# A change to a kernel

A Trainium2 kernel in raw Bass for eight cores. Each change is traced through the code before it is run; then its result is given, and at the end why.

## The inputs

From the reference program:

~~~python
D_MODEL = 1024
BATCH = 8
SEQ = 8192
DEPTH = 2
DEC_BATCH = 8
DEC_SEQ = 64
CHUNK = 64
N_META = 16
N_MIXERS = 2
N_GDN_LAYERS = (DEPTH + 1) // 2
N_RWKV_LAYERS = DEPTH // 2
EPS = 1e-6
D_FF = -(-8 * D_MODEL // (3 * 256)) * 256
GDN_HEADS = 8
GDN_DK = 128
GDN_DV = 128
GDN_KDIM = GDN_HEADS * GDN_DK
GDN_VDIM = GDN_HEADS * GDN_DV
GDN_QKV = 2 * GDN_KDIM + GDN_VDIM
GDN_IN = GDN_QKV + GDN_VDIM + 2 * GDN_HEADS
CONV_W = 4
RWKV_N = 64
RWKV_HEADS = D_MODEL // RWKV_N
D_DECAY_LORA = max(32, int(round(1.8 * D_MODEL ** 0.5 / 32)) * 32)
D_AAA_LORA = max(32, int(round(1.8 * D_MODEL ** 0.5 / 32)) * 32)
D_GATE_LORA = max(32, int(round(0.6 * D_MODEL ** 0.8 / 32)) * 32)
N_MU = 6
GN_EPS = 64e-5
def setup_inputs(seed: int = 0) -> dict:
    key = jax.random.key(seed)
    keys = jax.random.split(key, 48)
    it = iter(range(48))
    def nrm(shape, scale):
        return jax.random.normal(keys[next(it)], shape, jnp.float32) * scale
    def uni(shape, lo, hi):
        return jax.random.uniform(keys[next(it)], shape, jnp.float32, lo, hi)
    NG, NR, D = N_GDN_LAYERS, N_RWKV_LAYERS, D_MODEL
    dt = jnp.exp(uni((NG, GDN_HEADS), math.log(1e-3), math.log(1e-1)))
    return {
        'x_prompt': nrm((BATCH, SEQ, D), 1.0),
        'x_sample': nrm((DEC_BATCH, DEC_SEQ, D), 1.0),
        'cache_gdn_conv': nrm((NG, DEC_BATCH, CONV_W - 1, GDN_QKV), 1.0),
        'state_gdn': nrm((NG, DEC_BATCH, GDN_HEADS, GDN_DK, GDN_DV), 0.1),
        'cache_rwkv_shift': nrm((NR, DEC_BATCH, 1, D), 1.0),
        'state_rwkv': nrm((NR, DEC_BATCH, RWKV_HEADS, RWKV_N, RWKV_N), 0.1),
        'meta_tokens': nrm((N_META, D), 1.0),
        'norm_mix': 1.0 + nrm((DEPTH, D), 0.02),
        'norm_ffn': 1.0 + nrm((DEPTH, D), 0.02),
        'norm_final': 1.0 + nrm((D,), 0.02),
        'gdn_w_in': nrm((NG, D, GDN_IN), D ** -0.5),
        'gdn_conv_w': nrm((NG, CONV_W, GDN_QKV), CONV_W ** -0.5),
        'gdn_a_log': jnp.log(uni((NG, GDN_HEADS), 1.0, 16.0)),
        'gdn_dt_bias': dt + jnp.log(-jnp.expm1(-dt)),
        'gdn_o_norm': 1.0 + nrm((NG, GDN_DV), 0.02),
        'gdn_w_out': nrm((NG, GDN_VDIM, D), GDN_VDIM ** -0.5),
        'rwkv_mu': uni((NR, N_MU, D), 0.0, 1.0),
        'rwkv_w0': uni((NR, D), -5.5, -0.5),
        'rwkv_w1': nrm((NR, D, D_DECAY_LORA), D ** -0.5),
        'rwkv_w2': nrm((NR, D_DECAY_LORA, D), 0.1 * D_DECAY_LORA ** -0.5),
        'rwkv_a0': nrm((NR, D), 0.1),
        'rwkv_a1': nrm((NR, D, D_AAA_LORA), D ** -0.5),
        'rwkv_a2': nrm((NR, D_AAA_LORA, D), 0.1 * D_AAA_LORA ** -0.5),
        'rwkv_g1': nrm((NR, D, D_GATE_LORA), D ** -0.5),
        'rwkv_g2': nrm((NR, D_GATE_LORA, D), D_GATE_LORA ** -0.5),
        'rwkv_k_k': 0.85 + nrm((NR, D), 0.02),
        'rwkv_k_a': 1.0 + nrm((NR, D), 0.02),
        'rwkv_r_k': nrm((NR, RWKV_HEADS, RWKV_N), 0.1),
        'rwkv_w_r': nrm((NR, D, D), D ** -0.5),
        'rwkv_w_k': nrm((NR, D, D), D ** -0.5),
        'rwkv_w_v': nrm((NR, D, D), D ** -0.5),
        'rwkv_w_o': nrm((NR, D, D), D ** -0.5),
        'rwkv_ln_w': 1.0 + nrm((NR, D), 0.02),
        'rwkv_ln_b': nrm((NR, D), 0.02),
        'ffn_w_gate': nrm((DEPTH, D, D_FF), D ** -0.5),
        'ffn_w_up': nrm((DEPTH, D, D_FF), D ** -0.5),
        'ffn_w_down': nrm((DEPTH, D_FF, D), D_FF ** -0.5),
    }
~~~

## The kernel

This version passes the check below. Parts that the changes do not touch are left out, as marked.

~~~python
import math
from contextlib import ExitStack
import numpy as np
import concourse.bass as bass
import concourse.mybir as mybir
from concourse.bass_utils import run_bass_kernel_spmd
F32 = mybir.dt.float32
BF16 = mybir.dt.bfloat16
AF = mybir.ActivationFunctionType
ALU = mybir.AluOpType
D = 1024
SEQ = 8192
NMETA = 16
TP = SEQ + NMETA
DEC = 64
NROWS = TP + DEC
DFF = 2816
NFC = DFF // 128
GIN = 4112
EPS = 1e-6
GN_EPS = 64e-5
NEG = -1.0e5
ENGS = ("pe", "act", "dve", "pool", "sp")
DBG_A = False
DBG_B = False
class Reg:
    __slots__ = ("name", "w", "r", "psum")
    def __init__(self, name, psum=False):
        self.name = name
        self.w = None
        self.r = []
        self.psum = psum
class Prog:
    def __init__(self, sems):
        self.free_sems = list(sems)
        self.q = {e: [] for e in ENGS}
        self.cnt = {e: 0 for e in ENGS}
        self.esem = {e: self.free_sems.pop() for e in ENGS}
        self.waited = {e: {} for e in ENGS}
        self.dsem = {}
    def _waits(self, eng, deps):
        best = {}
        for (sk, sem, val) in deps:
            if sk == "pe" and eng == "pe":
                continue
            if self.waited[eng].get(sk, 0) >= val:
                continue
            if best.get(sk, (None, 0))[1] < val:
                best[sk] = (sem, val)
        out = []
        for sk, (sem, val) in best.items():
            self.waited[eng][sk] = val
            out.append((sem, val))
        return out
    def op(self, eng, fn, reads=(), writes=(), dma=None, skip_waw=False):
        deps = []
        for b in list(reads) + ([] if skip_waw else list(writes)):
            if b.w is not None:
                deps.append(b.w)
        for b in writes:
            deps.extend(b.r)
        for b in reads:
            if b.psum:
                deps.extend(ev_ for ev_ in b.r if ev_[0] != eng)
        waits = self._waits(eng, deps)
        if dma is None:
            self.cnt[eng] += 1
            ev = (eng, self.esem[eng], self.cnt[eng])
            inc = (self.esem[eng], 1)
        else:
            if dma not in self.dsem:
                self.dsem[dma] = [self.free_sems.pop(), 0]
            ent = self.dsem[dma]
            ent[1] += 16
            ev = ("d:" + dma, ent[0], ent[1])
            inc = (ent[0], 16)
        self.q[eng].append((waits, fn, inc))
        for b in writes:
            b.w = ev
            b.r = []
        for b in reads:
            if b not in writes:
                b.r.append(ev)
        return ev
    def barrier(self):
        evs = [(e, self.esem[e], self.cnt[e]) for e in ENGS if self.cnt[e] > 0]
        evs += [("d:" + k, v[0], v[1]) for k, v in self.dsem.items() if v[1] > 0]
        for e in ENGS:
            ws = []
            for (sk, sem, val) in evs:
                if sk == e:
                    continue
                if self.waited[e].get(sk, 0) >= val:
                    continue
                self.waited[e][sk] = val
                ws.append((sem, val))
            if ws:
                self.q[e].append((ws, None, None))
    def replay(self, eng, e):
        for (waits, fn, inc) in self.q[eng]:
            for (sem, val) in waits:
                e.wait_ge(sem, val)
            if fn is not None:
                ins = fn(e)
                ins.then_inc(inc[0], inc[1])
class Arena:
    def __init__(self, ap, nwords):
        self.ap = ap
        self.n = nwords
        self.off = 0
    def alloc(self, shape, dtype):
        free = 1
        for s in shape[1:]:
            free *= s
        words = free if dtype == F32 else (free + 1) // 2
        words = (words + 7) // 8 * 8
        assert self.off + words <= self.n, f"arena overflow {self.off}+{words}>{self.n}"
        v = self.ap[:, self.off:self.off + words]
        self.off += words
        if dtype != F32:
            v = v.bitcast(dtype)
        v = v[:, 0:free]
        if len(shape) == 3:
            v = v.rearrange("p (a b) -> p a b", a=shape[1], b=shape[2])
        elif len(shape) == 4:
            v = v.rearrange("p (a b c) -> p a b c", a=shape[1], b=shape[2], c=shape[3])
        return v
def build_program(SEQ=SEQ, phases=(1, 2, 3, 4)):
    TP = SEQ + NMETA
    NROWS = TP + DEC
    nc = bass.Bass("TRN2", target_bir_lowering=False)
    def din(name, shape):
        return nc.dram_tensor(name, list(shape), F32, kind="ExternalInput").ap()
    def dout(name, shape):
        return nc.dram_tensor(name, list(shape), F32, kind="ExternalOutput").ap()
# ... lines 136 to 178 left out
    hs = [nc.dram_tensor(f"hscr{i}", [NROWS, D], F32, kind="Internal").ap() for i in range(3)]
    tiles = [("p", 0, NMETA, ("meta", 0))]
# ... lines 181 to 183 left out
    with ExitStack() as es:
        sems = [es.enter_context(nc.semaphore(f"sm{i}")) for i in range(100)]
        P = Prog(sems)
        NW = 53100
        arena_t = es.enter_context(nc.sbuf_tensor("arena", [128, NW], F32))
        A = Arena(arena_t[:], NW)
        psf = [es.enter_context(nc.psum_tensor(f"ps{i}", [128, 512], F32)) for i in range(8)]
        psr = [Reg(f"ps{i}", psum=True) for i in range(8)]
        pcount = [0]
        def bank():
            i = pcount[0] % 8
            pcount[0] += 1
            return psf[i][:], psr[i]
        def bankb(b):
            return b.bitcast(BF16)
        rr = [0]
        def ev2():
            rr[0] += 1
            return "act" if rr[0] % 2 else "dve"
        def mm(out, lhsT, rhs, start, stop, reads, writes):
            P.op("pe", lambda e: e.matmul(out, lhsT, rhs, start=start, stop=stop), reads, writes)
        def tr(out, in_, ident, reads, writes):
            P.op("pe", lambda e: e.transpose(out, in_, ident), reads, writes)
        def act(out, in_, func, reads, writes, bias=None, scale=None, accum_out=None):
            kw = {}
            if bias is not None:
                kw["bias"] = bias
            if scale is not None:
                kw["scale"] = scale
            if accum_out is not None:
                kw["accum_out"] = accum_out
            P.op("act", lambda e: e.activation(out, in_, func, **kw), reads, writes)
        def tt(eng, out, in0, in1, op, reads, writes):
            P.op(eng, lambda e: e.tensor_tensor(out, in0, in1, op), reads, writes)
        def ts(eng, out, in0, s1, op0, reads, writes, s2=None, op1=None):
            if op1 is None:
                P.op(eng, lambda e: e.tensor_scalar(out, in0, s1, None, op0), reads, writes)
            else:
                P.op(eng, lambda e: e.tensor_scalar(out, in0, s1, s2, op0, op1), reads, writes)
        def stt(out, in0, scalar, in1, op0, op1, reads, writes):
            P.op("dve", lambda e: e.scalar_tensor_tensor(out, in0, scalar, in1, op0, op1), reads, writes)
        def cp(eng, out, in_, reads, writes):
            if eng == "act":
                P.op("act", lambda e: e.copy(out, in_), reads, writes)
            else:
                P.op(eng, lambda e: e.tensor_copy(out, in_), reads, writes)
        def recip(out, in_, reads, writes):
            P.op("dve", lambda e: e.reciprocal(out, in_), reads, writes)
        def memset(eng, ap, val, writes):
            P.op(eng, lambda e: e.memset(ap, val), (), writes)
        def dma(eng, out, in_, reads, writes, key, skip_waw=False, **kw):
            P.op(eng, lambda e: e.dma_start(out=out, in_=in_, **kw), reads, writes, dma=key, skip_waw=skip_waw)
        Rc = Reg("consts")
        ident_f = A.alloc([128, 128], F32)
        ident_b = A.alloc([128, 128], BF16)
        ones_f = A.alloc([128, 128], F32)
        ones_b = A.alloc([128, 128], BF16)
        zeros_f = A.alloc([128, 128], F32)
        imask_u = A.alloc([128, 128], F32)
        smask_u = A.alloc([128, 128], F32)
        smask_l = A.alloc([128, 128], F32)
        bdmask = A.alloc([128, 128], F32)
        offmask = A.alloc([128, 128], F32)
        negmask = A.alloc([128, 128], F32)
        eps_t = A.alloc([128, 4], F32)
        memset("pool", ones_f, 1.0, [Rc])
        memset("pool", zeros_f, 0.0, [Rc])
        memset("pool", eps_t[:, 0:1], EPS, [Rc])
        memset("pool", eps_t[:, 1:2], 1.0, [Rc])
        memset("pool", eps_t[:, 2:3], GN_EPS, [Rc])
        memset("pool", eps_t[:, 3:4], 0.0, [Rc])
        def asel(out, in_, cmp_op, fill, base, cm, step):
            P.op("pool", lambda e: e.affine_select(out, in_, [[step, 128]], cmp_op, fill,
                                                   base=base, channel_multiplier=cm), [Rc], [Rc])
        asel(imask_u, ones_f, ALU.is_ge, 0.0, 0, -1, 1)
        asel(smask_u, ones_f, ALU.is_gt, 0.0, 0, -1, 1)
        asel(smask_l, ones_f, ALU.is_gt, 0.0, 0, 1, -1)
        asel(ident_f, ones_f, ALU.is_equal, 0.0, 0, -1, 1)
        asel(negmask, zeros_f, ALU.is_ge, NEG, 0, -1, 1)
        cp("pool", bdmask, smask_u, [Rc], [Rc])
        memset("pool", bdmask[0:64, 64:128], 0.0, [Rc])
        memset("pool", offmask, 0.0, [Rc])
        memset("pool", offmask[0:64, 64:128], 1.0, [Rc])
        cp("pool", ident_b, ident_f, [Rc], [Rc])
        cp("pool", ones_b, ones_f, [Rc], [Rc])
        persist_off = A.off
        def load_w(dst, src, K, key, reg):
            for kc in range(K):
                dma("pool", dst[:, kc, :], src[kc * 128:(kc + 1) * 128, :], [], [reg], key,
                    skip_waw=(kc > 0), max_dma_last_dim=4096)
        def load_featmajor(dst, src_vec, C, stage, stage_reg, dst_reg, key):
            dma("sp", stage[0:C, 0:128], src_vec.rearrange("(c p) -> c p", p=128), [], [stage_reg], key)
            b, br = bank()
            tr(b[:, 0:C], stage[0:C, 0:128], ident_f[0:C, 0:C], [stage_reg, Rc], [br])
            cp("dve", dst, b[:, 0:C], [br], [dst_reg])
        def rmsnorm_T(xt, Rx, n, gfm, Rg, hn, Rhn, hnT, RhnT, small, Rsm, junk, Rjunk):
            act(junk[:n, :], xt[:n, :], AF.Square, [Rx], [Rjunk, Rsm], accum_out=small[:n, 0:1])
            act(small[:n, 1:2], small[:n, 0:1], AF.Ln, [Rsm, Rc], [Rsm], bias=eps_t[:n, 0:1], scale=1.0 / D)
            act(small[:n, 2:3], small[:n, 1:2], AF.Exp, [Rsm], [Rsm], scale=-0.5)
            ts("dve", hn[:n, :], xt[:n, :], small[:n, 2:3], ALU.mult, [Rx, Rsm], [Rhn])
            b, br = bank()
            bb = bankb(b).rearrange("p (a b) -> p a b", a=8, b=128)
            for kc in range(8):
                tr(bb[:, kc, :n], hn[:n, kc * 128:(kc + 1) * 128], ident_b[:n, :n], [Rhn, Rc], [br])
            for kc in range(8):
                eng = ev2()
                if eng == "act":
                    act(hnT[:, kc, :n], bb[:, kc, :n], AF.Copy, [br, Rg], [RhnT], scale=gfm[:, kc:kc + 1])
                else:
                    ts("dve", hnT[:, kc, :n], bb[:, kc, :n], gfm[:, kc:kc + 1], ALU.mult, [br, Rg], [RhnT])
        def neumann_gen(Bsrc, BTsrc, RB, RBT, n, nf, PR, RPR, PT, RPT, G, res, psum_acc=False):
            cur = 0
            tt("pool", PR[0][:n, :, 1, :n], Bsrc, ident_f[:n, :n].unsqueeze(1).to_broadcast([n, G, n]), ALU.add,
               [RB, Rc], [RPR[0]])
            Pk = Bsrc
            PTk = BTsrc
            RPk, RPTk = RB, RBT
            Rk = PR[0][:n, :, 1, :n]
            RRk = RPR[0]
            for k in range(0, nf):
                last = (k == nf - 1)
                if k == 0:
                    if nf == 1:
                        break
                    nxt = 1 - cur
                    b1, b1r = bank()
                    b2, b2r = bank()
                    v1 = b1.rearrange("p (g c) -> p g c", g=4, c=128)
                    v2 = b2.rearrange("p (g c) -> p g c", g=4, c=128)
                    for hh in range(G):
                        mm(v1[:n, hh, :n], PTk[:, hh, :], Pk[:, hh, :], True, True, [RPk, RPTk], [b1r])
                        mm(v2[:n, hh, :n], Pk[:, hh, :], PTk[:, hh, :], True, True, [RPk, RPTk], [b2r])
                    cp("act", PR[nxt][:n, :, 0, :n], v1[:n, 0:G, :n], [b1r], [RPR[nxt]])
                    cp("dve", PT[nxt][:n, :, :n], v2[:n, 0:G, :n], [b2r], [RPT[nxt]])
                    cp("pool", PR[nxt][:n, :, 1, :n], Rk, [RRk], [RPR[nxt]])
# ... lines 319 to 327 left out
                if not last:
# ... lines 329 to 334 left out
                    for hh in range(G):
# ... lines 336 to 343 left out
                        if psum_acc:
                            mm(tgt[:n, hh % 2, 1, :n], ident_b[:n, :n], PR[cur][:n, hh, 1, :n], False, True,
                               [Rc, RRk], [tgr])
                        mm(vc[:n, hh, :n], Pk[:, hh, :], PTk[:, hh, :], True, True, [RPk, RPTk], [bcr])
                    for (vv, vr, h0) in ((va, bar, 0), (vb, bbr, 2)):
# ... lines 349 to 354 left out
                        else:
                            tt("dve", PR[nxt][:n, h0:h0 + gcount, 1, :n], vv[:n, 0:gcount, 1, :n],
                               PR[cur][:n, h0:h0 + gcount, 1, :n], ALU.add, [vr, RPR[cur]], [RPR[nxt]])
                    cp("act", PT[nxt][:n, :, :n], vc[:n, 0:G, :n], [bcr], [RPT[nxt]])
                else:
                    ba, bar = bank()
                    va = ba.rearrange("p (g c) -> p g c", g=4, c=128)
                    for hh in range(G):
                        mm(va[:n, hh, :n], PTk[:, hh, :], PR[cur][:n, hh, 1, :n], True, not psum_acc, [RPTk, RRk], [bar])
                        if psum_acc:
                            mm(va[:n, hh, :n], ident_b[:n, :n], PR[cur][:n, hh, 1, :n], False, True, [Rc, RRk], [bar])
                    if psum_acc:
                        cp("act", PR[nxt][:n, :, 1, :n], va[:n, 0:G, :n], [bar], [RPR[nxt]])
                    else:
                        tt("dve", PR[nxt][:n, :, 1, :n], va[:n, 0:G, :n], PR[cur][:n, :, 1, :n], ALU.add,
                           [bar, RPR[cur]], [RPR[nxt]])
                cur = nxt
# ... lines 372 to 378 left out
        def neumann(Bsrc, BTsrc, RB, RBT, n, nf, PR, RPR, PT, RPT, G):
            res = []
            for _ in neumann_gen(Bsrc, BTsrc, RB, RBT, n, nf, PR, RPR, PT, RPT, G, res):
                pass
            return res[0]
        def phase_gdn():
            A.off = persist_off
            Rw = Reg("w_in")
            Rwo = Reg("w_out")
# ... lines 388 to 401 left out
            b, br = bank()
            tr(b[:, 0:96], stage[0:96, :], ident_f[0:96, 0:96], [Rst, Rc], [br])
            cp("dve", cw, b[:, 0:96], [br], [Rcw])
            for idx in range(96):
                ts("pool" if idx % 2 else "dve", diag[:, idx, :], ident_f, cw[:, idx:idx + 1],
                   ALU.mult, [Rc, Rcw], [Rdiag])
            prm = A.alloc([128, 32], F32)
            Rprm = Reg("prm")
            dma("sp", prm[:, 0:8], gdn_a_log.partition_broadcast(128), [], [Rprm], "prm")
            dma("sp", prm[:, 8:16], gdn_dt_bias.partition_broadcast(128), [], [Rprm], "prm2")
            act(prm[:, 0:8], prm[:, 0:8], AF.Exp, [Rprm], [Rprm])
            ts("dve", prm[:, 0:8], prm[:, 0:8], -1.0, ALU.mult, [Rprm], [Rprm])
            onb = A.alloc([128, 128], F32)
            Ronb = Reg("onb")
# ... lines 416 to 453 left out
            ET = A.alloc([128, 8, 128], F32)
            RET = [Reg(f"ET{i}") for i in range(4)]
# ... lines 456 to 459 left out
            NSETS = 2
            NACT = NSETS
            SETS = []
            for si in range(NSETS):
                PRs = [A.alloc([128, 2, 2, 128], F32) for _ in range(2)]
                PTs = [A.alloc([128, 2, 128], F32) for _ in range(2)]
                SETS.append(dict(PR=PRs, RPR=[Reg(f"gPR{si}a"), Reg(f"gPR{si}b")], PT=PTs,
                                 RPT=[Reg(f"gPT{si}a"), Reg(f"gPT{si}b")],
                                 B0=A.alloc([128, 2, 128], F32), RB0=Reg(f"gB0{si}"),
                                 B0T=A.alloc([128, 2, 128], F32), RB0T=Reg(f"gB0T{si}"),
                                 tmpA=A.alloc([128, 2, 128], F32), RtmpA=Reg(f"gtmpA{si}"),
# ... lines 471 to 478 left out
            S = A.alloc([128, 8, 128], F32)
            RS = [Reg(f"S{i}") for i in range(4)]
# ... lines 481 to 484 left out
            def load_x(ti):
                seq, row0, n, (kind, k) = tiles[ti]
                slot = ti % 2
                if kind == "meta":
                    src = meta_tokens
                elif kind == "x":
                    src = x_prompt[k * 128:(k + 1) * 128, :]
                else:
                    src = x_sample
                dma("sp", xt[slot][:n, :], src, [], [Rxt[slot]], f"xt{slot}")
            ext = {"g": None, "done": None}
            def step_ext():
                if ext["g"] is not None:
                    try:
                        next(ext["g"])
                    except StopIteration:
                        ext["g"] = None
                        if ext["done"] is not None:
                            ext["done"]()
                            ext["done"] = None
            def drain_ext():
                while ext["g"] is not None:
                    step_ext()
            def head(ti):
                seq, row0, n, (kind, k) = tiles[ti]
                slot = ti % 2
                x_ = xt[slot]
# ... lines 512 to 515 left out
                zs, Rzs = zss[ti % 2], Rzss[ti % 2]
                if first and seq == "p":
                    memset("pool", S, 0.0, RS)
                    memset("pool", Sb, 0.0, RSb)
                    memset("pool", pre[:, :, 0:3], 0.0, Rpre)
                elif first:
# ... lines 522 to 525 left out
                    else:
                        dma("sp", stage[0:72, :], cache_gdn_conv.rearrange("r (c p) -> (r c) p", p=128), [], [Rst], "st")
                        b, br = bank()
                        mm(b[:, 0:72], stage[0:72, :], ident_f[0:72, 0:72], True, True, [Rst, Rc], [br])
                        cp("dve", pre[:, :, 0:3], b[:, 0:72].rearrange("p (r c) -> p c r", r=3, c=24), [br], Rpre)
                else:
# ... lines 532 to 547 left out
                if lastt and not DBG_A:
                    b, br = bank()
                    mm(b[0:72, 0:128], nbT.rearrange("p r c -> p (r c)"), ident_f, True, True, [RnbT, Rc], [br])
                    cp("dve", stage[0:72, :], b[0:72, 0:128], [br], [Rst])
                    dma("sp", o_gdn_conv[seq].rearrange("r (c p) -> (r c) p", p=128), stage[0:72, :], [Rst], [], "nb3" + seq)
                for s in range(2):
                    b, br = bank()
# ... lines 555 to 562 left out
                act(gs[:n, 0:8], b[:n, 8:16], AF.Sigmoid, [br], [Rgs])
                ts("dve", gs[:n, 8:16], gs[:n, 0:8], -1.0, ALU.mult, [Rgs], [Rgs])
                tt("dve", gs[:n, 16:24], b[:n, 0:8], prm[:n, 8:16], ALU.add, [br, Rprm], [Rgs])
                yield
                stt(gs[:n, 24:32], gs[:n, 16:24], -1.0, gs[:n, 16:24], ALU.mult, ALU.max, [Rgs], [Rgs])
                act(gs[:n, 24:32], gs[:n, 24:32], AF.Exp, [Rgs], [Rgs], scale=-1.0)
                act(gs[:n, 24:32], gs[:n, 24:32], AF.Ln, [Rgs, Rc], [Rgs], bias=eps_t[:n, 1:2])
                stt(gs[:n, 16:24], gs[:n, 16:24], 0.0, gs[:n, 24:32], ALU.max, ALU.add, [Rgs], [Rgs])
                tt("dve", gs[:n, 16:24], gs[:n, 16:24], prm[:n, 0:8], ALU.mult, [Rgs, Rprm], [Rgs])
                yield
# ... lines 573 to 575 left out
                cp("dve", gs[:n, 32:40], b[:n, 0:8], [br], [Rgs])
                act(gs[:n, 40:48], b[:n, 0:8], AF.Exp, [br], [Rgs])
                cp("dve", gs[:, 48:56], b[:, 8:16], [br], [Rgs])
                act(gs[:, 56:64], b[:, 8:16], AF.Exp, [br], [Rgs])
                tt("dve", gs[:n, 64:72], gs[:n, 48:56], gs[:n, 32:40], ALU.subtract, [Rgs], [Rgs])
                act(gs[:n, 64:72], gs[:n, 64:72], AF.Exp, [Rgs], [Rgs])
                yield
            def mid(ti):
                seq, row0, n, (kind, k) = tiles[ti]
                slot = ti % 2
                x_ = xt[slot]
# ... lines 587 to 592 left out
                def cd_gen():
                    for half in range(2):
                        for g4 in (half, 2 + half, 4 + half):
# ... lines 596 to 604 left out
                            if g4 < 4:
# ... lines 606 to 611 left out
                                else:
                                    for j in range(4):
                                        mm(b2v[:, j, :n], ones_b, sq[0][:, j, :n], True, True, [Rc, Rsq[0]], [b2r])
                                act(tmp2[sl][:, :, :n], b2v[:, :, :n], AF.Ln, [b2r, Rc], [Rtmp2[sl]], bias=eps_t[:, 0:1])
                                act(tmp2[sl][:, :, :n], tmp2[sl][:, :, :n], AF.Exp, [Rtmp2[sl]], [Rtmp2[sl]], scale=-0.5)
                                if g4 < 2:
                                    stt(qkn[:, g4 * 4:(g4 + 1) * 4, :n], tmpc[sl][:, :, :n], 128.0 ** -0.5, tmp2[sl][:, :, :n],
                                        ALU.mult, ALU.mult, [Rtmpc[sl], Rtmp2[sl]], [Rqkn[g4]])
                                else:
# ... lines 621 to 626 left out
                        b, br = bank()
                        bb = bankb(b).rearrange("p (a b) -> p a b", a=8, b=128)
                        for hh in range(4):
                            tr(bb[:n, hh, :], qkn[:, 8 + half * 4 + hh, :n], ident_b, [Rqkn[2 + half], Rc], [br])
                        bV2, bV2r = bank()
                        bbv = bankb(bV2).rearrange("p (a b) -> p a b", a=8, b=128)
                        for hh in range(4):
                            tr(bbv[:n, hh, :], vT[:, half * 4 + hh, :n], ident_b, [RvT[half], Rc], [bV2r])
                        tt("dve", kG[:n, hs_, :], bb[:n, 0:4, :], gs[:n, 40 + half * 4:44 + half * 4].unsqueeze(2).to_broadcast([n, 4, 128]),
                           ALU.mult, [br, Rgs], [Rktok[half]])
                        tt("dve", kd[:n, hs_, :], bb[:n, 0:4, :], gs[:n, 64 + half * 4:68 + half * 4].unsqueeze(2).to_broadcast([n, 4, 128]),
                           ALU.mult, [br, Rgs], [Rktok[half]])
                        cp("act", vtok[:n, hs_, :], bbv[:n, 0:4, :], [bV2r], [Rktok[half]])
                        yield half
                def f_gen(p, S_):
                    h0 = p * 2
                    half = p // 2
                    PR, RPR, PT, RPT = S_["PR"], S_["RPR"], S_["PT"], S_["RPT"]
                    B0, RB0, B0T, RB0T = S_["B0"], S_["RB0"], S_["B0T"], S_["RB0T"]
                    tmpA, RtmpA, OffT, ROff, tmpE, RtmpE = S_["tmpA"], S_["RtmpA"], S_["OffT"], S_["ROff"], S_["tmpE"], S_["RtmpE"]
                    Rq, Rk_ = Rqkn[half], Rqkn[2 + half]
                    bG, bGr = bank()
                    vG = bG.rearrange("p (g c) -> p g c", g=4, c=128)
                    for hh in range(2):
                        h = h0 + hh
                        mm(vG[:, hh, :n], gs[:n, 16 + h:17 + h].to_broadcast([n, 128]), imask_u[:n, :n], True, True,
                           [Rgs, Rc], [bGr])
                    for hh in range(2):
                        h = h0 + hh
                        stt(ET[:n, h, :n], vG[:n, hh, :n], gs[:n, 32 + h:33 + h], negmask[:n, :n], ALU.subtract, ALU.add,
                            [bGr, Rgs, Rc], [RET[p]])
                    act(ET[:n, h0:h0 + 2, :n], ET[:n, h0:h0 + 2, :n], AF.Exp, [RET[p]], [RET[p]])
                    act(tmpE[:, :, :n], vG[:, 0:2, :n], AF.Exp, [bGr], [RtmpE])
                    tt("pool", qgT[:, h0:h0 + 2, :n], qkn[:, h0:h0 + 2, :n], tmpE[:, :, :n], ALU.mult, [Rq, RtmpE], [RqgT[p]])
                    yield
                    bK, bKr = bank()
                    vK = bK.rearrange("p (g c) -> p g c", g=4, c=128)
                    for hh in range(2):
                        h = h0 + hh
                        mm(vK[:n, hh, :n], qkn[:, 8 + h, :n], qkn[:, 8 + h, :n], True, True, [Rk_], [bKr])
                        mm(vK[:n, 2 + hh, :n], qkn[:, 8 + h, :n], qkn[:, h, :n], True, True, [Rk_, Rq], [bKr])
                    for hh in range(2):
                        h = h0 + hh
                        stt(tmpA[:n, hh, :n], vK[:n, hh, :n], gs[:n, 8 + h:9 + h], ET[:n, h, :n], ALU.mult, ALU.mult,
                            [bKr, Rgs, RET[p]], [RtmpA])
                    tt("dve", qkT[:n, h0:h0 + 2, :n], vK[:n, 2:4, :n], ET[:n, h0:h0 + 2, :n], ALU.mult, [bKr, RET[p]], [RqkT[p]])
                    tt("pool", B0[:n, :, :n], tmpA[:n, :, :n], bdmask[:n, :n].unsqueeze(1).to_broadcast([n, 2, n]), ALU.mult,
                       [RtmpA, Rc], [RB0])
                    if n == 128:
                        tt("pool", OffT[:n, :, :n], tmpA[:n, :, :n], offmask[:n, :n].unsqueeze(1).to_broadcast([n, 2, n]), ALU.mult,
                           [RtmpA, Rc], [ROff])
                    yield
                    bT, bTr = bank()
                    vT_ = bT.rearrange("p (g c) -> p g c", g=4, c=128)
                    for hh in range(2):
                        mm(vT_[:n, hh, :n], B0[:n, hh, :n], ident_f[:n, :n], True, True, [RB0, Rc], [bTr])
                    cp("act", B0T[:n, :, :n], vT_[:n, 0:2, :n], [bTr], [RB0T])
                    yield
                    res = []
                    for _ in neumann_gen(B0[:n, :, :n], B0T[:n, :, :n], RB0, RB0T, n, nf, PR, RPR, PT, RPT, 2, res):
                        yield
                    Rfin, RRfin = res[0]
                    if n == 128:
                        Dm, RDm = PT[0], RPT[0]
                        T1, RT1 = PT[1], RPT[1]
                        T1T, RT1T = tmpA, RtmpA
                        b1, b1r = bank()
                        v1 = b1.rearrange("p (g c) -> p g c", g=4, c=128)
                        for hh in range(2):
                            mm(v1[:, hh, :], Rfin[:, hh, :], ident_f, True, True, [RRfin, Rc], [b1r])
                        cp("act", Dm, v1[:, 0:2, :], [b1r], [RDm])
                        yield
                        b2, b2r = bank()
                        v2 = b2.rearrange("p (g c) -> p g c", g=4, c=128)
                        for hh in range(2):
                            mm(v2[:, hh, :], Dm[:, hh, :], OffT[:, hh, :], True, True, [RDm, ROff], [b2r])
                        cp("dve", T1, v2[:, 0:2, :], [b2r], [RT1])
                        yield
                        b3, b3r = bank()
                        v3 = b3.rearrange("p (g c) -> p g c", g=4, c=128)
                        for hh in range(2):
                            mm(v3[:, hh, :], T1[:, hh, :], ident_f, True, True, [RT1, Rc], [b3r])
                        cp("act", T1T, v3[:, 0:2, :], [b3r], [RT1T])
                        yield
                        b4, b4r = bank()
                        v4 = b4.rearrange("p (g c) -> p g c", g=4, c=128)
                        for hh in range(2):
                            mm(v4[:, hh, :], T1T[:, hh, :], Rfin[:, hh, :], True, True, [RT1T, RRfin], [b4r])
                        tt("dve", MinvT[:, h0:h0 + 2, :], v4[:, 0:2, :], Rfin, ALU.add, [b4r, RRfin], [RMinv[p]])
                    else:
                        cp("dve", MinvT[:n, h0:h0 + 2, :n], Rfin, [RRfin], [RMinv[p]])
                    yield
                    bW, bWr = bank()
                    vW = bW.rearrange("p (g c) -> p g c", g=4, c=128)
                    for hh in range(2):
                        h = h0 + hh
                        mm(vW[:, hh, :n], kG[:n, h, :], MinvT[:n, h, :n], True, True, [Rktok[half], RMinv[p]], [bWr])
                    ts("dve", nsolw[:, h0:h0 + 2, :n], vW[:, 0:2, :n], -1.0, ALU.mult, [bWr], [Rnsolw[p]])
                    yield
                    bV, bVr = bank()
                    vV = bV.rearrange("p (g c) -> p g c", g=4, c=128)
                    for hh in range(2):
                        h = h0 + hh
                        mm(vV[:n, hh, :], MinvT[:n, h, :n], vtok[:n, h, :], True, False, [RMinv[p], Rktok[half]], [bVr])
                        mm(vV[:n, hh, :], nsolw[:, h, :n], Sb[:, h, :], False, True, [Rnsolw[p], RSb[p]], [bVr])
                    tt("dve", vnew[:n, h0:h0 + 2, :], vV[:n, 0:2, :],
                       gs[:n, h0:h0 + 2].unsqueeze(2).to_broadcast([n, 2, 128]), ALU.mult, [bVr, Rgs], [Rvnew[p]])
                    yield
                    drain_ext()
                    bO, bOr = bank()
                    vO = bO.rearrange("p (g c) -> p g c", g=4, c=128)
                    for hh in range(2):
                        h = h0 + hh
                        mm(vO[:n, hh, :], qgT[:, h, :n], Sb[:, h, :], True, False, [RqgT[p], RSb[p]], [bOr])
                        mm(vO[:n, hh, :], qkT[:n, h, :n], vnew[:n, h, :], False, True, [RqkT[p], Rvnew[p]], [bOr])
                    cp("act", o[:n, h0 * 128:(h0 + 2) * 128], bO[:n, 0:256], [bOr], [Ro[p]])
                    bS, bSr = bank()
                    vS = bS.rearrange("p (g c) -> p g c", g=4, c=128)
                    for hh in range(2):
                        h = h0 + hh
                        mm(vS[:, hh, :], kd[:n, h, :], vnew[:n, h, :], True, True, [Rktok[half], Rvnew[p]], [bSr])
                    for hh in range(2):
                        h = h0 + hh
                        stt(S[:, h, :], S[:, h, :], gs[:, 56 + h:57 + h], vS[:, hh, :], ALU.mult, ALU.add,
                            [RS[p], Rgs, bSr], [RS[p]])
                    cp("pool", Sb[:, h0:h0 + 2, :], S[:, h0:h0 + 2, :], [RS[p]], [RSb[p]])
                cg = cd_gen()
# ... lines 754 to 757 left out
                while cd_alive or active or next_p < 4:
                    if cd_alive:
                        try:
                            r = next(cg)
                            if r is not None:
                                ready.add(r)
                        except StopIteration:
                            cd_alive = False
# ... lines 766 to 775 left out
                if lastt:
                    dma("sp", o_gdn_state[seq].rearrange("h d e -> d h e"), S, RS, [], "Sst" + seq)
            def tail(ti):
                seq, row0, n, (kind, k) = tiles[ti]
                slot = ti % 2
                x_ = xt[slot]
# ... lines 782 to 789 left out
                yield
                act(gs[:n, 80:88], gs[:n, 72:80], AF.Ln, [Rgs2, Rc], [Rgs2], bias=eps_t[:n, 0:1], scale=1.0 / 128)
                act(gs[:n, 80:88], gs[:n, 80:88], AF.Exp, [Rgs2], [Rgs2], scale=-0.5)
                ov = o.rearrange("p (a b) -> p a b", a=8, b=128)
                tt("dve", ov[:n], ov[:n], gs[:n, 80:88].unsqueeze(2).to_broadcast([n, 8, 128]), ALU.mult, Ro + [Rgs2], Ro)
# ... lines 795 to 799 left out
                b, br = bank()
                bb = bankb(b).rearrange("p (a b) -> p a b", a=8, b=128)
                for kc in range(8):
                    tr(bb[:, kc, :n], yg[:n, kc * 128:(kc + 1) * 128], ident_b[:n, :n], [Ryg, Rc], [br])
                cp("act", ygT[:, :, :n], bb[:, :, :n], [br], [RygT])
                yield
                for s in range(2):
                    b, br = bank()
                    for kc in range(8):
                        mm(b[:n, :], ygT[:, kc, :n], w_out[:, kc, s * 512:(s + 1) * 512], kc == 0, kc == 7, [RygT, Rwo], [br])
                    tt("dve", x_[:n, s * 512:(s + 1) * 512], b[:n, :], x_[:n, s * 512:(s + 1) * 512], ALU.add, [br, Rx], [Rx])
                    yield
                dma("sp", hs[0][row0:row0 + n, :], x_[:n, :], [Rx], [], f"xst{slot}")
                yield
            def run_il(gens):
                gens = [g for g in gens if g is not None]
                while gens:
                    for g in list(gens):
                        try:
                            next(g)
                        except StopIteration:
                            gens.remove(g)
# ... lines 822 to 848 left out
            drain_ext()
            P.barrier()
        def phase_ffn(layer, src, dst, final):
            A.off = persist_off
            Rwg, Rwu, Rwd = Reg("wg"), Reg("wu"), Reg("wd")
            wg = A.alloc([128, 8, DFF], BF16)
# ... lines 855 to 868 left out
            NSL = 6
# ... lines 870 to 893 left out
            def load_x(ti):
                seq, row0, n, _ = tiles[ti]
                slot = ti % NSL
                dma("sp", xt[slot][:n, :], src[row0:row0 + n, :], [], [Rxt[slot]], f"fx{slot}")
            NPRE = 5
            for ti in range(min(NPRE, len(tiles))):
                load_x(ti)
            nloaded = min(NPRE, len(tiles))
            for mac in macros:
                offs = []
                NT = 0
# ... lines 905 to 907 left out
                for j, ti in enumerate(mac):
                    seq, row0, n, (kind, k) = tiles[ti]
                    slot = ti % NSL
                    rmsnorm_T(xt[slot], Rxt[slot], n, gfm, Rg, hn, Rhn, hnT[:, :, offs[j]:offs[j] + n], RhnT,
# ... lines 912 to 922 left out
                for j, ti in enumerate(mac):
                    seq, row0, n, (kind, k) = tiles[ti]
                    slot = ti % NSL
                    x_ = xt[slot]
# ... lines 927 to 948 left out
            P.barrier()
        def phase_rwkv(src, dst):
            phase_rwkv_impl(src, dst)
        def phase_rwkv_impl(src, dst):
# ... lines 953 to 1024 left out
            NTMP = 14
# ... lines 1026 to 1043 left out
            GL = A.alloc([128, 8], F32)
            RGL = [Reg(f"GL{i}") for i in range(8)]
# ... lines 1046 to 1054 left out
            NSETS = 3
            SETS = []
# ... lines 1057 to 1075 left out
            PG = A.alloc([128, 2, 64], F32)
            RP = [Reg(f"P{i}") for i in range(8)]
            RPb = [Reg(f"Pb{i}") for i in range(8)]
            RPG = [Reg("PG0"), Reg("PG1")]
# ... lines 1080 to 1086 left out
            def load_x(ti):
                seq, row0, n, _ = tiles[ti]
                slot = ti % 2
                dma("sp", xt[slot][:n, :], src[row0:row0 + n, :], [], [Rxt[slot]], f"xt{slot}")
            ext = {"g": None, "done": None}
            def step_ext():
                if ext["g"] is not None:
                    try:
                        next(ext["g"])
                    except StopIteration:
                        ext["g"] = None
                        if ext["done"] is not None:
                            ext["done"]()
                            ext["done"] = None
            def drain_ext():
                while ext["g"] is not None:
                    step_ext()
            def head(ti):
# ... lines 1105 to 1113 left out
                XR, XW, XK, XV, XA, XG = 0, 1, 2, 3, 4, 5
# ... lines 1115 to 1152 left out
                XR, XW, XK, XV, XA, XG = 0, 1, 2, 3, 4, 5
# ... lines 1154 to 1183 left out
            def mid(ti):
# ... lines 1185 to 1193 left out
                XR, XW, XK, XV, XA, XG = 0, 1, 2, 3, 4, 5
# ... lines 1195 to 1197 left out
                def prep_gen():
                    for pair in range(4):
# ... lines 1200 to 1203 left out
                        for oc in ocs:
                            T_, RT = T2[oc], R2[oc]
# ... lines 1206 to 1222 left out
                        for oc in ocs:
                            T_, RT = T2[oc], R2[oc]
                            sl = oc % 2
                            L = []
# ... lines 1227 to 1230 left out
                            def ssq(T_=T_, RT=RT, sl=sl):
                                bs_, bsr = bank()
                                mm(bs_[:, 0:n], blk64, sqb[sl][:, :n], True, True, [Rk2, Rsqb[sl]], [bsr])
                                act(T_[RT_][:, :n], bs_[:, 0:n], AF.Ln, [bsr, Rc], [RT[RT_]], bias=eps_t[:, 0:1])
# ... lines 1235 to 1373 left out
            def tail(ti):
# ... lines 1375 to 1383 left out
                XR, XW, XK, XV, XA, XG = 0, 1, 2, 3, 4, 5
# ... lines 1385 to 1423 left out
            def run_il(gens):
                gens = [g for g in gens if g is not None]
                while gens:
                    for g in list(gens):
                        try:
                            next(g)
                        except StopIteration:
                            gens.remove(g)
# ... lines 1432 to 1470 left out
            def _(e):
                P.replay("pe", e)
            @block.scalar
            def _(e):
                P.replay("act", e)
            @block.vector
            def _(e):
                P.replay("dve", e)
            @block.gpsimd
            def _(e):
                P.replay("pool", e)
            @block.sync
            def _(e):
                P.replay("sp", e)
    return nc
_NC = None
IN_NAMES_PER_CORE = {
# ... lines 1488 to 1497 left out
def kernel(**inputs):
    global _NC
    if _NC is None:
        _NC = build_program()
# ... lines 1502 to 1516 left out
    R = res.results
    def st(name, lead=None):
        a = np.stack([np.asarray(R[i][name], dtype=np.float32) for i in range(8)], axis=0)
        return a if lead is None else a[None]
# ... lines 1521 to 1524 left out
~~~

## The check

Each version is built for the chip and then run in the instruction-level simulator with its race detector on. The run must end, and the outputs must be finite and agree with the reference within bounds. A version can fail by a data race, a semaphore race, a deadlock, NaN or inf, wrong values, a read of memory that it has not written, or a refusal by the build. The simulator fills memory that was never written with NaN and refuses most reads of bytes that still belong to an earlier tile.

## Change 1, to the kernel above

~~~diff
--- before.py
+++ after.py
@@ -266,6 +266,88 @@
         memset("pool", offmask[0:64, 64:128], 1.0, [Rc])
         cp("pool", ident_b, ident_f, [Rc], [Rc])
         cp("pool", ones_b, ones_f, [Rc], [Rc])
+        def prologue():
+            save = A.off
+            fa = A.alloc([128, 1024], F32)
+            fb = A.alloc([128, 1024], F32)
+            fo = A.alloc([128, 1024], F32)
+            ha = A.alloc([128, 1024], BF16)
+            hb = A.alloc([128, 1024], BF16)
+            ho = A.alloc([128, 1024], BF16)
+            Rf = Reg("pro")
+            memset("pool", fa, 0.5, [Rf])
+            memset("pool", fb, 0.25, [Rf])
+            memset("pool", ha, 0.5, [Rf])
+            memset("pool", hb, 0.25, [Rf])
+            memset("pool", fo, 0.25, [Rf])
+            P.barrier()
+            def seq(n_, f):
+                P.barrier()
+                for i_ in range(n_):
+                    f(i_)
+            def pm(i_, src, k0, k, m0, m, n_):
+                o_ = psf[i_ % 8][m0:m0 + m, 0:n_]
+                P.op("pe", lambda e: e.matmul(o_, src[k0:k0 + k, 0:m], src[k0:k0 + k, 128:128 + n_], start=True, stop=True), [Rf], [psr[i_ % 8]])
+            T4 = [(0, 0), (64, 64), (0, 64), (64, 0)]
+            for n_ in (64, 128, 256):
+                seq(32, lambda i_: pm(i_, ha, 0, 128, 0, 128, n_))
+            for n_ in (64, 128):
+                seq(32, lambda i_: pm(i_, ha, 0, 64, 0, 64, n_))
+                seq(32, lambda i_: pm(i_, ha, T4[i_ % 2][0], 64, T4[i_ % 2][1], 64, n_))
+                seq(32, lambda i_: pm(i_, ha, T4[i_ % 4][0], 64, T4[i_ % 4][1], 64, n_))
+            seq(16, lambda i_: pm(i_, fa, 0, 128, 0, 128, 128))
+            seq(16, lambda i_: pm(i_, fa, 0, 128, 0, 128, 64))
+            for n_ in (64, 128):
+                seq(32, lambda i_: pm(i_, fa, T4[i_ % 2][0], 64, T4[i_ % 2][1], 64, n_))
+                seq(32, lambda i_: pm(i_, fa, T4[i_ % 4][0], 64, T4[i_ % 4][1], 64, n_))
+            seq(32, lambda i_: pm(i_, ha, 0, 128 if i_ % 2 else 64, 0, 128 if i_ % 2 else 64, 128))
+            seq(32, lambda i_: pm(i_, ha, 64 * (i_ % 2), 64, 0, 128, 128))
+            seq(32, lambda i_: pm(i_, ha, 0, 128, 64 * (i_ % 2), 64, 128))
+            seq(16, lambda i_: tr(psf[i_ % 8][:, 0:128], fa[:, 0:128], ident_f, [Rf, Rc], [psr[i_ % 8]]))
+            seq(16, lambda i_: tr(bankb(psf[i_ % 8][:])[:, 0:128], ha[:, 0:128], ident_b, [Rf, Rc], [psr[i_ % 8]]))
+            f5, g5, o5, h5, k5, p5 = fa[:, 0:512], fb[:, 0:512], fo[:, 0:512], ha[:, 0:512], hb[:, 0:512], ho[:, 0:512]
+            ps5 = psf[0][:]
+            P.barrier()
+            seq(8, lambda i_: pm(i_, ha, 0, 128, 0, 128, 512))
+            P.barrier()
+            for eng in ("dve", "pool"):
+                seq(3, lambda i_: tt(eng, o5, f5, g5, ALU.mult, [], []))
+                seq(3, lambda i_: tt(eng, p5, h5, k5, ALU.mult, [], []))
+                seq(3, lambda i_: tt(eng, p5, f5, k5, ALU.mult, [], []))
+                seq(3, lambda i_: tt(eng, p5, f5, g5, ALU.mult, [], []))
+                if eng == "dve":
+                    seq(3, lambda i_: P.op(eng, lambda e: e.scalar_tensor_tensor(o5, f5, fb[:, 0:1], g5, ALU.mult, ALU.mult), [], []))
+                if eng == "dve":
+                    seq(3, lambda i_: P.op(eng, lambda e: e.scalar_tensor_tensor(p5, h5, fb[:, 0:1], k5, ALU.mult, ALU.mult), [], []))
+                seq(3, lambda i_: ts(eng, o5, f5, fb[:, 0:1], ALU.mult, [], []))
+                seq(3, lambda i_: ts(eng, p5, f5, fb[:, 0:1], ALU.mult, [], []))
+                seq(3, lambda i_: ts(eng, p5, h5, fb[:, 0:1], ALU.mult, [], []))
+                seq(3, lambda i_: cp(eng, p5, f5, [], []))
+                seq(3, lambda i_: cp(eng, p5, h5, [], []))
+                seq(3, lambda i_: cp(eng, o5, f5, [], []))
+                if eng == "dve":
+                    seq(3, lambda i_: P.op(eng, lambda e: e.tensor_tensor_scan(o5, f5, g5, 0.0, ALU.mult, ALU.add), [], []))
+            seq(3, lambda i_: recip(o5, f5, [], []))
+            seq(3, lambda i_: cp("dve", o5, ps5, [], []))
+            seq(3, lambda i_: cp("dve", p5, ps5, [], []))
+            seq(3, lambda i_: tt("dve", p5, ps5, f5, ALU.mult, [], []))
+            seq(3, lambda i_: tt("dve", p5, ps5, h5, ALU.mult, [], []))
+            seq(3, lambda i_: stt(p5, ps5, fb[:, 0:1], f5, ALU.mult, ALU.mult, [], []))
+            seq(3, lambda i_: ts("dve", p5, ps5, fb[:, 0:1], ALU.mult, [], []))
+            seq(3, lambda i_: P.op("dve", lambda e: e.tensor_reduce(fo[:, 0:8], f5.rearrange("p (a b) -> p a b", a=8, b=64), mybir.AxisListType.X, ALU.add), [], []))
+            seq(3, lambda i_: P.op("dve", lambda e: e.transpose(p5, h5), [], []))
+            seq(3, lambda i_: cp("act", o5, f5, [], []))
+            seq(3, lambda i_: cp("act", p5, h5, [], []))
+            seq(3, lambda i_: cp("act", p5, ps5, [], []))
+            seq(3, lambda i_: act(p5, ps5, AF.Exp, [], []))
+            seq(3, lambda i_: act(p5, ps5, AF.Exp, [], [], bias=fb[:, 0:1]))
+            seq(3, lambda i_: act(p5, ps5, AF.Exp, [], [], bias=fb[:, 0:1], scale=fb[:, 1:2]))
+            seq(3, lambda i_: act(p5, f5, AF.Tanh, [], [], scale=0.5))
+            seq(3, lambda i_: act(ps5, ps5, AF.Exp, [], []))
+            seq(3, lambda i_: act(fo[0:1, 0:512], fa[0:1, 0:512], AF.Ln, [], []))
+            P.barrier()
+            A.off = save
+        prologue()
         persist_off = A.off
         def load_w(dst, src, K, key, reg):
             for kc in range(K):
@@ -679,7 +761,7 @@
                     bT, bTr = bank()
                     vT_ = bT.rearrange("p (g c) -> p g c", g=4, c=128)
                     for hh in range(2):
-                        mm(vT_[:n, hh, :n], B0[:n, hh, :n], ident_f[:n, :n], True, True, [RB0, Rc], [bTr])
+                        tr(vT_[:n, hh, :n], B0[:n, hh, :n], ident_f[:n, :n], [RB0, Rc], [bTr])
                     cp("act", B0T[:n, :, :n], vT_[:n, 0:2, :n], [bTr], [RB0T])
                     yield
                     res = []
@@ -693,7 +775,7 @@
                         b1, b1r = bank()
                         v1 = b1.rearrange("p (g c) -> p g c", g=4, c=128)
                         for hh in range(2):
-                            mm(v1[:, hh, :], Rfin[:, hh, :], ident_f, True, True, [RRfin, Rc], [b1r])
+                            tr(v1[:, hh, :], Rfin[:, hh, :], ident_f, [RRfin, Rc], [b1r])
                         cp("act", Dm, v1[:, 0:2, :], [b1r], [RDm])
                         yield
                         b2, b2r = bank()
@@ -705,7 +787,7 @@
                         b3, b3r = bank()
                         v3 = b3.rearrange("p (g c) -> p g c", g=4, c=128)
                         for hh in range(2):
-                            mm(v3[:, hh, :], T1[:, hh, :], ident_f, True, True, [RT1, Rc], [b3r])
+                            tr(v3[:, hh, :], T1[:, hh, :], ident_f, [RT1, Rc], [b3r])
                         cp("act", T1T, v3[:, 0:2, :], [b3r], [RT1T])
                         yield
                         b4, b4r = bank()
~~~

### Trace

1. Hunks in order.
 - Hunk 1 adds `prologue()` between the constant setup and `persist_off = A.off`. It allocates `fa, fb, fo` (1024 fp32 words each) and `ha, hb, ho` (1024 bf16, 512 words each), one `Reg("pro")`, memsets on Pool, matmuls and transposes into `psf[0..7]`, and runs of three DVE, Pool and ACT ops through `seq`, all with empty `reads` and `writes`. It ends with a barrier and `A.off = save`.
 - Hunk 2 turns the `B0` → `vT_` matmul against `ident_f` into `tr`.
 - Hunk 3 does the same for `Rfin` → `v1`.
 - Hunk 4 does the same for `T1` → `v3`.

2. Space. The prologue takes 3·1024 + 3·512 = 4608 words on top of constants of under 1500 words, against 53100. `A.off = save` gives them back before `persist_off` is read, so no phase layout moves.

3. Memsets. Pool writes `fa`, `fb`, `ha`, `hb`, `fo` whole, each with `[Rf]`, so each waits for the previous one. `ho` is not memset. Is it read before it is written? `p5 = ho[:, 0:512]` appears only as an output. `fo` is also only an output. Every SBUF input of the elementwise runs (`f5`, `g5`, `h5`, `k5`, `fb[:, 0:1]`, `fb[:, 1:2]`) lies in a memset buffer. No unwritten read here.

4. PE runs. `pm` reads `src[k0:k0+k, 128:128+n_]`; the widest is 128:640 of 1024. For `i_=0` of a T4 run, K rows 0..63 go to PSUM partitions 0..63 of bank 0; for `i_=1`, rows 64..127 go to partitions 64..127 of bank 1; for `i_=31` of a `T4[i_ % 4]` run the bank is 7 and the tile is (64, 0). Starts are 0 or 64, which the Trainium skill's TensorE page allows as tile positions. The operands name `Rf` and write `psr[i_ % 8]`; PE-on-PE waits are skipped by `if sk == "pe" and eng == "pe"`.
 Could two row tiles meet in one bank? In a T4 run with `i_ % 2` or `i_ % 4`, a bank always gets the same tile, since 8 is a multiple of both. The boundary between runs is less tidy, but eight banks separate the uses, and the TensorE page says that matmuls complete in program order.

5. Bank 0 before the elementwise part. `seq(8, lambda i_: pm(i_, ha, 0, 128, 0, 128, 512))` writes all 512 columns and 128 partitions of `psf[0]` at `i_=0`. The value is 128 · 0.5 · 0.5 = 32. The following `P.barrier()` makes DVE, ACT and Pool wait for PE's count. `ps5` is thus written, and no PE access runs beside the later reads.

6. The elementwise runs. First trip: `seq(3, lambda i_: tt(eng, o5, f5, g5, ALU.mult, [], []))` with `eng = "dve"`. `seq` calls `P.barrier()` once and then issues three ops. In `op`, `deps` starts empty and both loops over `reads` and `writes` have nothing to walk, so `_waits` returns no wait. The queue entries are `([], fn, (esem, 1))` three times. All three write `fo[:, 0:512]`.
 Does the barrier order them? It stands in front of the first one only, and inside it `if sk == e: continue` drops an engine's own count. So instruction 2 writes the bytes of instruction 1 with nothing waited, and instruction 3 likewise. The next run's `p5` writes have the same shape: three bf16 products into `ho`, then the mixed-dtype runs write `ho` again, with a barrier between that DVE itself never waits in.

7. Is an engine's own queue order enough? In the passing code `_waits` exempts only PE; a DVE op that depends on a DVE op gets a wait on its own semaphore, for example the chain of `stt` and `tt` on `Rgs`. The skill's VectorE page states that its DRAIN does not make a same-engine read-after-write safe, so queue order there is not completion order. It does not state a write-after-write rule as such. The GPSIMD page says that consecutive Pool instructions are no barrier between Q7 cores; the Pool runs rewrite the same partitions on the same core, so that page alone does not condemn them. The suspicion is left at unordered writes on DVE, with a stronger access sought.

8. A read-after-write in the same style: `seq(3, lambda i_: act(ps5, ps5, AF.Exp, [], []))`. Trip 1 reads bank 0 and writes bank 0; trip 2 reads those same bytes with no wait; trip 3 again. ACT's increments go to `esem["act"]`, which no ACT instruction waits for here. This is a true read of data that an earlier ScalarE instruction writes, ordered by nothing but the queue, and the VectorE page names ScalarE too (an accumulator output used as the next `scale` is read stale). It is a race on any schedule, since the instruction streams are fixed.

9. The values of that run. Bank 0 holds 32. The first exp gives about 7.9e13, the second is infinite in fp32, and the third stays infinite. Nothing afterwards reads `ps5`: the last `act` uses `fa[0:1, 0:512]`, and later uses of bank 0 begin with `start=True` matmuls or transposes. The infinity is an intermediate value that may be noticed, but it comes late, after the DVE runs.
 The other exps give exp(32.25), exp(8.25) and exp(32), which fit bf16. Ln of 0.5 and Tanh of 0.25 are ordinary.

10. Cross-engine order in the prologue. DVE writes `o5`, then Pool writes `o5`: Pool's barrier wait covers DVE's full count. Then DVE's `recip` waits for Pool, and ACT waits for DVE. The closing `P.barrier()` orders the phases' other engines and the DMA issuers behind these accesses, including PE's next use of bank 0. Cross-engine pairs close.

11. Operand rules. Pool ops take only SBUF (`o5, p5, f5, g5, h5, k5, fb[:, 0:1]`); `ps5` goes only to DVE and ACT, one PSUM tensor input each. The only elementwise PSUM write is fp32. `scalar_tensor_tensor` is kept off Pool by `if eng == "dve"`. For the DVE `transpose`, 128 by 512 divides by 32. Argument forms of `tensor_tensor_scan` and `tensor_reduce` cannot be checked against a printed use.

12. Hunks 2 to 4. `tr(vT_[:n, hh, :n], B0[:n, hh, :n], ident_f[:n, :n], ...)` gives `in.T @ identity`, which is what `mm(out, B0, ident_f, True, True)` computed. `B0`, `Rfin` and `T1` come from fp32 allocations, `ident_f` is fp32 and the banks are fp32, so dtypes match. Sizes are n = 16, 64 and 128, square. Two `hh` trips write separate 128-column parts of one bank and nothing accumulates, so cleared bits are harmless. Registers `bTr`, `b1r`, `b3r` and the reads are unchanged. No fault.

13. Weighing. The transposes are sound, and the prologue leaves the real computation's memory, banks and arena offset intact. The fault expected is the set of unregistered ops: the first unordered pair is the second DVE `tt` into `o5`, and the clearest is the in-place ACT exp on `ps5`. The infinity in that run is second. A checker that trusts queue order on DVE and ACT would let the version through, provided that it ignores the infinity. The forecast is a data race reported in the prologue. The prologue measures instructions, but the kernel behind it is still meant to give the right outputs.

Verdict before the run: it fails with a data race (chance of passing: 27 in 100).

### Result

The version failed with a data race.

~~~text
PsumBankConflict: PSUM bank conflict (core 0): PE WRITE(ps3) and the earlier PE WRITE(ps3) both use PSUM bank 3, partitions 0-31, and nothing orders them: the earlier instruction is PE instruction #124 and engine PE is only synchronized with PE instructions through #0. PSUM collision: two Tensor Engine matmuls from different row tiles (stationary operands at SBUF partitions 0 and 64, tiling mode 64x64) write the same PSUM bank quadrant (partitions 0-63 and 0-63) without ordering. The PE array runs different row tiles of one tiling mode concurrently; on trn2 this is NRT error 1004 (PSUM_COLLISION) at 4 or more fp32 columns per matmul and silently wrong sums at 1-2 columns.
Prior Instruction I-170 :  PE Matmult out=[dt.float32@ps3_set:[[512, 64], [1, 64]]] in=[dt.bfloat16@arena_set+8848:[[106200, 64], [1, 64]], dt.bfloat16@arena_set+8720:[[106200, 64], [1, 64]]] start_tensor_calc=True stop_tensor_calc=True tile_size=(64, 64) tile_position=(0, 0)  update:S[sm99]++1
Current Instruction I-210 :  PE Matmult out=[dt.float32@ps3_set:[[512, 64], [1, 64]]] in=[dt.bfloat16@arena_set+6805648:[[106200, 64], [1, 64]], dt.bfloat16@arena_set+6805520:[[106200, 64], [1, 64]]] start_tensor_calc=True stop_tensor_calc=True tile_size=(64, 64) tile_position=(64, 0)  update:S[sm99]++1
~~~

## Trying a fix

The message names two PE writes to ps3, partitions 0-63. After three 32-matmul runs, #124 is `i_=27` of the 64-by-64 run, tile (0, 0). Forty instructions later, I-210 is `i_=3` of the `T4[i_ % 4]` run, tile (64, 0); the run between wrote ps3 from `(64, 64)` into partitions 64-127. `_waits` skips PE on PE and `barrier` skips `sk == e`, so `seq` orders nothing across that boundary. PE must wait for its own count there; inside a run each bank keeps one tile, so `seq` is the place. The same slip leaves the repeated DVE, Pool and ACT ops with empty lists unordered, most plainly `act(ps5, ps5, AF.Exp, [], [])`: these get own-count waits after each op. Its repeated exp of 32 also overflows, so a scale keeps it finite.

~~~diff
--- before.py
+++ after.py
@@ -282,8 +282,15 @@
             memset("pool", fo, 0.25, [Rf])
             P.barrier()
+            def own(engs):
+                for e_ in engs:
+                    if P.cnt[e_] > P.waited[e_].get(e_, 0):
+                        P.waited[e_][e_] = P.cnt[e_]
+                        P.q[e_].append(([(P.esem[e_], P.cnt[e_])], None, None))
             def seq(n_, f):
                 P.barrier()
+                own(("pe",))
                 for i_ in range(n_):
                     f(i_)
+                    own(("act", "dve", "pool"))
             def pm(i_, src, k0, k, m0, m, n_):
                 o_ = psf[i_ % 8][m0:m0 + m, 0:n_]
@@ -344,5 +351,5 @@
             seq(3, lambda i_: act(p5, ps5, AF.Exp, [], [], bias=fb[:, 0:1], scale=fb[:, 1:2]))
             seq(3, lambda i_: act(p5, f5, AF.Tanh, [], [], scale=0.5))
-            seq(3, lambda i_: act(ps5, ps5, AF.Exp, [], []))
+            seq(3, lambda i_: act(ps5, ps5, AF.Exp, [], [], scale=0.01))
             seq(3, lambda i_: act(fo[0:1, 0:512], fa[0:1, 0:512], AF.Ln, [], []))
             P.barrier()
~~~

Every PE run now starts after all earlier PE writes complete, so a new row tile cannot overlap an old one; every other op completes before its engine's next one. Each wait names a count already queued on that engine, so no deadlock follows, and no semaphore or space is added. The scaled exp stays near 1. What remains uncertain is the simulator's handling of the mixed tile shapes and of the fp32 transposes in the main phase. Chance of passing: 77 in 100.

The patched version passed the check.

The run confirms that the version passes with PE's own-count wait before each run; it was not run on a chip. That wait cures the reported fault and gives up overlap across run boundaries. The waits after each ACT, DVE and Pool op and `scale=0.01` were not tested alone, so neither is proven needed, and they give up back-to-back issue and the unscaled exp. "every other op" holds only for ops issued through `seq`. The skip in `barrier` was another place to mend.

## Why change 1 failed

The rule is on the Trainium skill's PSUM page: different row tiles of one tiling mode must not write one PSUM bank and quadrant unordered. Before the change, the prologue's row-tiled runs did not exist, so these banks saw no such sequence at this point; the exemption of PE from its own waits had nothing here to hide.

Harm on a chip is unclear: the message names a collision error, but 39 matmuls lie between. Of these, 21 use the same tile (0, 0) as #124 and stream 64 columns each, and matmuls start in program order, so an actual overlap is unlikely. This is inferred, not run.

The trace in hindsight. The outcome was reached by a wrong cause. Step 13 rested it on "the second DVE `tt` into `o5`" and the ACT exp, but the reported pair is two matmuls.

Step 4 was the false turn: it dismissed the boundary between runs with "eight banks separate the uses". The row tile of a bank and quadrant changes there, and the cited completion order does not keep two row tiles from accessing one bank at the same time, by the PSUM page.

Step 6 read `if sk == e: continue` correctly but used it only for DVE. The DVE and ACT suspicion of steps 6 to 8, and the infinity of step 9, stay untested: the first run reported only the PE pair, and the patched version added order and a scale there together with the PE wait. Step 13 also erred in saying that a checker trusting queue order on DVE and ACT would let the version through: the reported PE pair fails it regardless.

To carry over. When a change adds matmuls with K below 128 at several start partitions, list per PSUM bank and quadrant the row tile of each write across run boundaries. Wherever the row tile of a bank and quadrant changes within one tiling mode, look for a wait or an explicit drain that orders the new write after the old one completes: a PE drain, a PE wait on PE's own semaphore, or a wait on another engine's instruction that itself waited for the old write.
